# A change to a kernel

A Trainium2 kernel in Tile. Each change is traced through the code before it is run; then its result is given, and at the end why.

## The inputs

From the reference program:

~~~python
D_MODEL = 1024
BATCH = 1
SEQ = 256
DEPTH = 1
D_MIX = D_MODEL
HEAD_DIM = 64
NSA_HEADS = 8
NSA_KV_HEADS = 2
NSA_WIDTH = NSA_HEADS * HEAD_DIM
KV_W = NSA_KV_HEADS * HEAD_DIM
CONV_GROUPS = 8
CONV_WIDTH = D_MIX - NSA_WIDTH
CONV_K = 3
CMP_BLK = 32
CMP_STRIDE = 16
SEL_BLK = 64
SEL_TOPN = 8
WINDOW = 512
Q_BLK = 64
FORCE_SCORE = 1e4
REL_BUCKETS = 32
REL_MAX_DIST = 128
PEER_HEADS = 8
PEER_NKEYS = 128
PEER_EXPERTS = PEER_NKEYS * PEER_NKEYS
PEER_QDIM = 128
PEER_TOPK = 16
PEER_CHUNK = 128
EPS = 1e-6
IN_SIZES = (NSA_WIDTH, KV_W, KV_W, KV_W, KV_W, KV_W, KV_W, NSA_HEADS * 3,
            CONV_WIDTH, CONV_WIDTH, CONV_WIDTH)
IN_COLS = sum(IN_SIZES)
SPLIT_POINTS = tuple(int(v) for v in np.cumsum(IN_SIZES)[:-1])
ATT_HEADS = 8
ATT_HEAD_DIM = 128
ATT_WIDTH = ATT_HEADS * ATT_HEAD_DIM
MOBA_BLOCK = 256
MOBA_TOPK = 3
Q_CHUNK = 128
ROPE_THETA = 500000.0
ROPE_DIM = ATT_HEAD_DIM // 4
GDN_HEADS = 8
GDN_KDIM = 128
GDN_VDIM = 128
GDN_KWIDTH = GDN_HEADS * GDN_KDIM
def setup_inputs(seed=0):
    out = dict(first_inputs(seed))
    for name, value in second_inputs(seed + 1).items():
        if name != "x":
            out[name + "_2"] = value
    return out
def setup_inputs(seed=0):
    import zlib
    import numpy as np
    out = dict(_drawn_inputs(seed))
    spreads = {}
    factors = {'ln_ffn_g': 2.837, 'cmp_pe_k': 8.0, 'norm_attn_g': 3.153, 'norm_conv_g': 3.226}
    for name, (base, spread) in spreads.items():
        noise = np.random.default_rng([zlib.crc32(name.encode()), seed]).standard_normal(out[name].shape)
        drawn = base * np.exp(spread * noise) if base else spread * noise
        out[name] = __import__('jax').numpy.asarray(drawn.astype(out[name].dtype))
    for name, factor in factors.items():
        out[name] = (out[name] * factor).astype(out[name].dtype)
    return out
~~~

## The kernel

This version passes the check below. Parts that the changes do not touch are left out, as marked.

~~~python
import numpy as np
from contextlib import ExitStack
import concourse.bass as bass
import concourse.tile as tile
from concourse import mybir
from concourse._compat import with_exitstack
F32 = mybir.dt.float32
F32R = mybir.dt.float32r
F16 = mybir.dt.float16
I32 = mybir.dt.int32
U32 = mybir.dt.uint32
AF = mybir.ActivationFunctionType
ALU = mybir.AluOpType
AX = mybir.AxisListType
PSUM = bass.MemoryType.PSUM
# ... lines 16 to 19 left out
        self.eng, self.pool, self.order, self.n, self.tag = eng, pool, order, ahead, tag
# ... lines 21 to 36 left out
        self.eng = nc.vector
# ... lines 38 to 56 left out
class Robin:
    def __init__(self, width):
        self.active, self.queue, self.width = [], [], width
    def add(self, gen):
        self.queue.append(gen)
# ... lines 62 to 70 left out
    def drain(self):
        while self.step():
            pass
# ... lines 74 to 80 left out
def tile_block(ctx, tc, a, VEC, out):
    nc = tc.nc
    V, S, P, T = nc.vector, nc.scalar, nc.gpsimd, nc.tensor
    ctx.enter_context(tc.manual_schedule())
    const = ctx.enter_context(tc.tile_pool(reuse_waits="tile", name="const", bufs=1))
    raw = ctx.enter_context(tc.tile_pool(reuse_waits="tile", name="raw", bufs=4))
    spl = ctx.enter_context(tc.tile_pool(reuse_waits="tile", name="spl", bufs=3))
    act = ctx.enter_context(tc.tile_pool(reuse_waits="tile", name="act", bufs=1))
    mmp = ctx.enter_context(tc.tile_pool(reuse_waits="tile", name="mmp", bufs=2, space=PSUM))
    xT = act.tile([128, 8, 256], F32, name="xT")
    vec = const.tile([128, a["vec"].shape[1]], F32, name="vec")
    blobs = {"vec": vec}
    def vc(name, i=0, n=None):
        b, o, w = VEC[name]
        return blobs[b][:, o + i:o + i + (w - i if n is None else n)]
    cn = vc
    ones = const.tile([128, 128], F32, name="ones")
    epst = const.tile([128, 1], F32, name="epst")
    V.memset(ones, 1.0)
    V.memset(epst, EPS)
    hH = act.tile([128, 8, 256], F32R, name="hH")
    hL = act.tile([128, 8, 256], F32R, name="hL")
    modT = const.tile([128, 48], F32, name="modT")
    w1 = Loads(nc.sync, raw, [a["w1"][i] for i in range(a["w1"].shape[0])], 4, "raw")
    ws = Splits(nc, w1, spl, 2)
    ph1 = ExitStack()
    nsa = ph1.enter_context(tc.tile_pool(reuse_waits="tile", name="nsa", bufs=1))
    n2 = ph1.enter_context(tc.tile_pool(reuse_waits="tile", name="n2", bufs=2))
    mp = ExitStack()
    modp = mp.enter_context(tc.tile_pool(reuse_waits="tile", name="modp", bufs=1))
    modr = mp.enter_context(tc.tile_pool(reuse_waits="tile", name="modr", bufs=4))
# ... lines 112 to 121 left out
    def rstd_bc(parts, n, name, pool=n2):
        ps = mmp.tile([128, 256], F32, tag="mm", name="ss")
# ... lines 124 to 126 left out
        S.activation(r, ps, AF.Sqrt, bias=epst, scale=1.0 / n)
# ... lines 128 to 144 left out
    bias = nsa.tile([128, 8, 256], F32, name="bias")
# ... lines 146 to 155 left out
        V.tensor_scalar(t, src, scale, shift, op0=ALU.mult, op1=ALU.add)
# ... lines 157 to 163 left out
        for _ in range(min(n, len(pending))):
            mod_col(m2.next(), pending.pop(0))
            m2.fill()
    def unit_T():
        H, L = ws.next()
        ps = mmp.tile([128, 256], F32, tag="mm", name="pj")
        split3(nc, ps, [((H[:, 128 * k:128 * k + 128], L[:, 128 * k:128 * k + 128]), (hH[:, k], hL[:, k])) for k in range(8)])
        return ps
# ... lines 172 to 182 left out
    px = ph1.enter_context(tc.tile_pool(reuse_waits="tile", name="px", bufs=2, space=PSUM))
    def proj():
# ... lines 185 to 190 left out
        ps = [px.tile([128, 256], F32, tag=t, name="pv", bufs=1) for t in ("s1", "s0")]
        for u in range(2):
            H, L = ws.next()
            for tt in range(2):
                s = slice(128 * tt, 128 * tt + 128)
                for kk in range(4):
                    k = 4 * u + kk
                    cs = slice(256 * kk, 256 * kk + 256)
# ... lines 199 to 202 left out
        for tt in range(2):
# ... lines 204 to 206 left out
        for tt in range(2):
            pt = px.tile([128, 24], F32, tag="t", name="pg")
# ... lines 209 to 232 left out
    def compress():
        for i, (w2, pe) in enumerate((("wk2", "pek"), ("wv2", "pev"))):
            blk = n2.tile([128, 32, 15], F32, tag="blk", name="blk")
            src = kcT[:, i]
# ... lines 237 to 264 left out
    def cmp_attn():
        for tt in range(2):
# ... lines 267 to 274 left out
            for g in range(2):
                V.tensor_tensor(e[:, 4 * g:4 * g + 4], ps[g], vc("cbias", 128 * tt + 64 * g, 64).rearrange("p (h n) -> p h n", h=4), op=ALU.add)
            V.tensor_reduce(m, e, axis=AX.X, op=ALU.max)
            V.tensor_tensor(e, e, m.to_broadcast([128, 8, 16]), op=ALU.subtract)
            S.activation(e, e, AF.Exp)
            yield
            V.tensor_reduce(m, e, axis=AX.X, op=ALU.add)
            V.reciprocal(m, m)
            V.scalar_tensor_tensor(m, gN[:, tt].rearrange("p (h b) -> p h b", b=3)[:, :, 0:1], cn("rowm")[:, tt:tt + 1], m, ALU.mult, ALU.mult)
            V.tensor_tensor(e, e, m.to_broadcast([128, 8, 16]), op=ALU.mult)
            pt = px.tile([128, 128], F32, tag="t", name="ct")
            T.transpose(pt, e.rearrange("p h n -> p (h n)"), cn("ident"))
            yield
            S.copy(PcT[:, tt], pt)
    ops = {}
    def head(h):
# ... lines 291 to 295 left out
        T.matmul(s1, lhsT=qT[p0:p0 + 64, m, 128:256], rhs=ks, start=True, stop=True)
        T.matmul(s0, lhsT=qT[p0:p0 + 64, m, 0:128], rhs=ks.rearrange("p (b k) -> p b k", b=2)[:, :, 0:128], start=True, stop=True)
# ... lines 298 to 302 left out
        for b in range(2):
            V.tensor_tensor_reduce(e0[:, b], s0[:, 128 * b:128 * b + 128], bias[:, h, 128:256], 1.0, NEG, ALU.add, ALU.max, mx[:, b:b + 1])
            V.tensor_tensor_reduce(e1[:, b], s1[:, 256 * b:256 * b + 256], bias[:, h], 1.0, NEG, ALU.add, ALU.max, mx[:, 2 + b:3 + b])
        V.tensor_scalar(mx, mx, -1.0, None, op0=ALU.mult)
        yield
        for b in range(2):
            S.activation(e0[:, b], e0[:, b], AF.Exp, bias=mx[:, b:b + 1], accum_out=sm[:, b:b + 1])
            S.activation(e1[:, b], e1[:, b], AF.Exp, bias=mx[:, 2 + b:3 + b], accum_out=sm[:, 2 + b:3 + b])
        yield
        V.reciprocal(sm, sm)
# ... lines 313 to 319 left out
        for b in range(2):
            T.transpose(t0[:, b, 0:128], e0[:, b], cn("ident"))
            T.transpose(t0[:, b, 128:256], e1[:, b, 0:128], cn("ident"))
            T.transpose(t1[:, b], e1[:, b, 128:256], cn("ident"))
# ... lines 324 to 326 left out
        S.copy(p0t, t0)
# ... lines 328 to 333 left out
        for b in range(2):
            vs = lambda kt: vN[:, kt, 128 * b + 64 * g:128 * b + 64 * g + 64]
            last = (b == 1 and g == 1)
            T.matmul(o[p0:p0 + 64], lhsT=vs(0), rhs=p0t[:, b], start=False, stop=False, skip_group_check=True)
            T.matmul(o[p0:p0 + 64, 128:256], lhsT=vs(1), rhs=p1t[:, b], start=False, stop=last, skip_group_check=True)
        yield
        if g == 1:
            S.copy(oa[:, m], ops.pop(m))
# ... lines 342 to 360 left out
    rr.drain()
    V.tensor_tensor(modT[:, 16:48], modT[:, 16:48], vc("bmod", 16, 32), op=ALU.add)
    V.scalar_tensor_tensor(A2, modT[:, 32:40], 1.0, vc("lnffn"), ALU.add, ALU.mult)
    for half, src in ((1, oc), (0, oa)):
        sqm = n2.tile([128, 4, 256], F32, tag="sqm", name="sqm")
        S.activation(sqm, src, AF.Square)
        r = rstd_bc([sqm[:, k] for k in range(4)], 512, "rs")
        for k in range(4):
            t = n2.tile([128, 256], F32, tag="aff", name="aff")
            kk = 4 * half + k
            V.scalar_tensor_tensor(t, src[:, k], vc("nmix", kk, 1), r, ALU.mult, ALU.mult)
            S.copy(hH[:, kk], t)
            V.tensor_tensor(hL[:, kk], t, hH[:, kk].bitcast(F32), op=ALU.subtract)
    sq2 = nsa.tile([128, 8, 256], F32, tag="sq", name="sq2")
    for k in range(8):
        V.scalar_tensor_tensor(xT[:, k], unit_T(), modT[:, 16 + k:17 + k], xT[:, k], ALU.mult, ALU.add)
        S.activation(sq2[:, k], xT[:, k], AF.Square)
    rs2 = rstd_bc([sq2[:, k] for k in range(8)], 1024, "rs")
    for k in range(8):
        t = n2.tile([128, 256], F32, tag="aff", name="aff")
        t2 = n2.tile([128, 256], F32, tag="aff2", name="aff2")
        V.scalar_tensor_tensor(t, xT[:, k], A2[:, k:k + 1], rs2, ALU.mult, ALU.mult)
        V.tensor_scalar(t2, t, modT[:, 24 + k:25 + k], None, op0=ALU.add)
        S.copy(hH[:, k], t2)
        V.tensor_tensor(hL[:, k], t2, hH[:, k].bitcast(F32), op=ALU.subtract)
# ... lines 386 to 389 left out
    HALF = 64
# ... lines 391 to 393 left out
    NC = SEG[8] + 8
    pe_ = ExitStack()
    ou = ExitStack()
    pk_p = pe_.enter_context(tc.tile_pool(reuse_waits="tile", name="pk_p", bufs=1))
    actp = pe_.enter_context(tc.tile_pool(reuse_waits="tile", name="actp", bufs=NA + 2))
    wp = pe_.enter_context(tc.tile_pool(reuse_waits="tile", name="wp", bufs=2))
    gps = pe_.enter_context(tc.tile_pool(reuse_waits="tile", name="gps", bufs=2, space=PSUM))
    G = pk_p.tile([128, HALF, 256], F32, name="G")
# ... lines 402 to 404 left out
    V.tensor_copy(iota2, cn("iota").unsqueeze(2).to_broadcast([128, 128, 2]))
    ro = ExitStack()
    rp1 = ro.enter_context(tc.tile_pool(reuse_waits="tile", name="rp1", bufs=1))
    rp2 = ro.enter_context(tc.tile_pool(reuse_waits="tile", name="rp2", bufs=2))
    rps = ro.enter_context(tc.tile_pool(reuse_waits="tile", name="rps", bufs=1, space=PSUM))
    pk = [actp.tile([128, 2, 128], F32, tag="act", name="pk") for _ in range(4)]
    qp = [actp.tile([128, 256], F32, tag="act", name="qp") for _ in range(8)]
# ... lines 412 to 416 left out
    for half in range(2):
        j0 = half * HALF
        seq += [("u", j0 + j) for j in range(NA)]
        seq.append(("g", half))
        for j in range(HALF):
            seq.append(("v", j0 + j))
            if NA + j < HALF:
# ... lines 424 to 426 left out
    for h in range(8):
        S.copy(qp[h], unit_T())
    ul.fill()
    scs = {}
    def scores(tt):
        ts_ = slice(128 * tt, 128 * tt + 128)
# ... lines 433 to 439 left out
    def routing(tt):
        ts_ = slice(128 * tt, 128 * tt + 128)
# ... lines 442 to 460 left out
        cs = rp1.tile([128, 8, NC], F32, tag="cs", name="cs")
        ce = rp1.tile([128, 8, NC], F32, tag="ce", name="ce")
        for dst, src in ((cs, v16), (ce, xf)):
            for i in range(8):
                n = NA_SEG[i]
                V.tensor_tensor(dst[:, :, SEG[i]:SEG[i] + n], src[:, :, 1, 0:n], src[:, :, 0, i:i + 1].to_broadcast([128, 8, n]), op=ALU.add)
            V.tensor_tensor(dst[:, :, SEG[8]:NC], src[:, :, 0, 8:16], src[:, :, 1, 0:1].to_broadcast([128, 8, 8]), op=ALU.add)
# ... lines 468 to 471 left out
        for h in range(8):
            wk = rp2.tile([128, NC], F32, tag="wk", name="wk")
            a8, b8 = tv[:, h, 0:8], tv[:, h, 8:16]
            V.max(a8, cs[:, h])
            V.max_index(tx[:, h, 0:8], a8, cs[:, h])
            V.match_replace(wk, a8, cs[:, h], NEG)
# ... lines 478 to 483 left out
        V.tensor_tensor(gt, tv, tv[:, :, 0:1].to_broadcast([128, 8, 16]), op=ALU.subtract)
        S.activation(gt, gt, AF.Exp)
        yield 0.8
        ev = rp1.tile([128, 8, 16], F32, tag="ev", name="ev")
        for h in range(8):
            eq = rp2.tile([128, 16, NC], F32, tag="eq", name="eq")
            V.tensor_tensor(eq, cn("iota")[:, 0:NC].unsqueeze(1).to_broadcast([128, 16, NC]),
                            txf[:, h].unsqueeze(2).to_broadcast([128, 16, NC]), op=ALU.is_equal)
            P.tensor_tensor(eq, eq, ce[:, h].unsqueeze(1).to_broadcast([128, 16, NC]), op=ALU.mult)
# ... lines 493 to 496 left out
        V.tensor_reduce(sm, gt, axis=AX.X, op=ALU.add)
        V.reciprocal(sm, sm)
        V.tensor_tensor(gt, gt, sm.to_broadcast([128, 8, 16]), op=ALU.mult)
# ... lines 500 to 503 left out
        T.transpose(pe, ev.rearrange("p h k -> p (h k)"), cn("ident"))
        T.transpose(pg, gt.rearrange("p h k -> p (h k)"), cn("ident"))
# ... lines 506 to 512 left out
        r1 = rp1.tile([128, 128], F32, tag="r1", name="r1")
        V.tensor_scalar(r1, pg, GS, None, op0=ALU.mult)
        V.tensor_copy(gB[:, 0, ts_], r1)
        V.tensor_tensor(gB[:, 1, ts_], r1, gB[:, 0, ts_], op=ALU.subtract)
        yield 1.8
    def gates(half, tt):
        prev = None
        for b in range(16):
            t0 = 128 * tt + 8 * b
            A8 = wp.tile([128, 4, 128, 2], F16, tag="A8", name="A8")
            B8 = wp.tile([128, 4, HALF, 2], F16, tag="B8", name="B8")
            Bk = wp.tile([128, 2, 4, HALF, 2], F16, tag="Bk", name="Bk")
# ... lines 525 to 527 left out
            V.tensor_tensor(B8, iota2[:, HALF * half:HALF * half + HALF].unsqueeze(1).to_broadcast([128, 4, HALF, 2]), bc(iT[:, 1], HALF), op=ALU.is_equal)
            for k in range(2):
                V.tensor_tensor(Bk[:, k], B8, bc(gB[:, k], HALF), op=ALU.mult)
            ps = gps.tile([128, 8, HALF], F32, tag="g", name="gp")
# ... lines 532 to 534 left out
            if prev is not None:
                S.activation(G[:, :, prev[1]:prev[1] + 8], prev[0].rearrange("p t j -> p j t"), AF.Copy, scale=1.0 / GS)
            prev = (ps, t0)
            yield 1.9
        S.activation(G[:, :, prev[1]:prev[1] + 8], prev[0].rearrange("p t j -> p j t"), AF.Copy, scale=1.0 / GS)
    def aux0():
        scores(0)
        yield 0.5
        for tt in range(2):
            yield from routing(tt)
            yield from gates(0, tt)
    def aux1():
        for tt in range(2):
            yield from gates(1, tt)
    acts, wts = {}, {}
    def gated(j):
        w = wp2.tile([128, 256], F32, tag="w", name="w")
        V.tensor_tensor(w, acts.pop(j), G[:, j % HALF], op=ALU.mult)
        return w
    def parts(j, w):
        wh = wp2.tile([128, 256], F32R, tag="whh", name="whh")
        wl = wp2.tile([128, 256], F32R, tag="wll", name="wll")
        S.copy(wh, w)
        V.tensor_tensor(wl, w, wh.bitcast(F32), op=ALU.subtract)
        wts[j] = (wh, wl)
    aux = aux0()
    credit = 0.0
    for kind, j in seq:
        if kind == "u":
            us.eng = P if aux is not None else V
            H, L = us.next()
            ps = mmp.tile([128, 256], F32, tag="mm", name="au")
            split3(nc, ps, [((H[:, 128 * k:128 * k + 128], L[:, 128 * k:128 * k + 128]), (hH[:, k], hL[:, k])) for k in range(8)])
# ... lines 568 to 570 left out
            if aux is not None:
                credit += 2.75
                while credit > 0:
                    cost = next(aux, None)
                    if cost is None:
                        break
                    credit -= cost
        elif kind == "g":
            for _ in aux:
                pass
            if j == 0:
                ro.close()
                wp2 = pe_.enter_context(tc.tile_pool(reuse_waits="tile", name="wp2", bufs=2))
                outp = ou.enter_context(tc.tile_pool(reuse_waits="tile", name="outp", bufs=1, space=PSUM, side="right"))
                po = [outp.tile([128, 2, 256], F32, name=f"po{i}") for i in range(4)]
            aux = None
        else:
# ... lines 588 to 597 stand in the diff
                ks = slice(128 * k, 128 * k + 128)
                T.matmul(o, lhsT=H[:, ks], rhs=wh, start=(first and k % 2 == 0), stop=False, skip_group_check=True)
                T.matmul(o, lhsT=H[:, ks], rhs=wl, start=False, stop=False, skip_group_check=True)
                T.matmul(o, lhsT=L[:, ks], rhs=wh, start=False, stop=last, skip_group_check=True)
            if j == HALF - 1:
                aux = aux1()
# ... lines 604 to 612 stand in the diff
    blk2 = b2.tile([128, a["blk2"].shape[1]], F32, name="blk2")
    blobs["blk2"] = blk2
    nc.gpsimd.dma_start(blk2, a["blk2"])
    w2l = Loads(nc.sync, raw, [a["w2"][i] for i in range(a["w2"].shape[0])], 4, "raw")
    ws = Splits(nc, w2l, spl, 2)
# ... lines 618 to 626 stand in the diff
        V.scalar_tensor_tensor(xT[:, k], po[k // 2][:, k % 2], modT[:, 40 + k:41 + k], xT[:, k], ALU.mult, ALU.add)
        q1 = nmp.tile([128, 256], F32, tag="q1", name="q1")
        q2 = nmp.tile([128, 256], F32, tag="q2", name="q2")
        S.activation(q2, xT[:, k], AF.Square, scale=vc("lnfin", k, 1))
        S.activation(q1, xT[:, k], AF.Square)
        T.matmul(sB, lhsT=ones, rhs=q2, start=(k == 0), stop=(k == 7))
        T.matmul(sA, lhsT=ones, rhs=q1, start=(k == 0), stop=(k == 7))
    ou.close()
    qs = ctx.enter_context(tc.tile_pool(reuse_waits="tile", name="qs", bufs=2, space=PSUM))
    r1 = b2.tile([128, 256], F32, name="r1")
    r12 = nmp.tile([128, 256], F32, tag="r12", name="r12", bufs=1)
    V.tensor_scalar(r12, sA, EPS, 1024.0 * EPS * EPS, op0=ALU.mult, op1=ALU.add)
# ... lines 639 to 644 stand in the diff
        V.scalar_tensor_tensor(t, xT[:, k], wpre[:, k:k + 1], r12, ALU.mult, ALU.mult)
# ... lines 646 to 658 stand in the diff
    MA = b2.tile([128, 8, 2, 384], F32, name="MA")
    se = ExitStack()
    sep = se.enter_context(tc.tile_pool(reuse_waits="tile", name="sep", bufs=1))
    sel = sep.tile([128, 24, 128], F32R, name="sel")
    RH = sep.tile([128, 256], F32R, name="RH")
    RL = sep.tile([128, 256], F32R, name="RL")
    V.memset(R, 0.0)
    for i, r0 in enumerate((0, 32, 64)):
        P.tensor_copy(sel[:, 8 * i:8 * i + 8], cn("ident")[:, r0:r0 + 8].unsqueeze(2).to_broadcast([128, 8, 128]))
    dsc = ctx.enter_context(tc.tile_pool(name="dsc", bufs=1, space=bass.MemoryType.DRAM))
    dM = dsc.tile([128, 256], F32, name="dM")
    dU = dsc.tile([128, 256], F32, name="dU")
    dT = dsc.tile([128, 256], F32, name="dT")
# ... lines 672 to 687 stand in the diff
        V.reciprocal(z_, z_)
        yield
        V.tensor_tensor(z_, z_, u_, op=ALU.mult)
        V.tensor_tensor(z2, z_, z_, op=ALU.mult)
        yield
        V.tensor_scalar(p_, z2, 1.0 / 19.0, None, op0=ALU.mult)
        for d in (17.0, 15.0, 13.0, 11.0, 9.0, 7.0, 5.0, 3.0):
# ... lines 695 to 698 left out
        V.tensor_scalar(x_, x_, 0.0, None, op0=ALU.max)
        yield
        V.scalar_tensor_tensor(p_, p_, 2.0, x_, ALU.mult, ALU.add)
        V.tensor_scalar(p_, p_, ea, -1.0, op0=ALU.mult, op1=ALU.mult)
        yield
        for tt in range(2):
            s = slice(128 * tt, 128 * tt + 128)
            V.tensor_tensor_scan(R[0:8, s], ones[0:8], p_[:, s], 0.0, ALU.mult, ALU.add)
    ssq = qs.tile([128, 256], F32, tag="a", name="ssq")
    def conv_unit(ch):
        ps = unit_T()
        w = lambda j: vc("convw2", 4 * ch + j, 1)
        y = w3.tile([128, 256], F32, tag="y", name="y", bufs=3)
        S.activation(y, ps, AF.Copy, scale=w(3))
        for j in (2, 1, 0):
            d = 3 - j
# ... lines 715 to 723 stand in the diff
    def key_rows():
        S.activation(rr_, ssq, AF.Sqrt, bias=epst)
        V.reciprocal(rr_, rr_)
        V.tensor_copy(R[96:104], rr_[96:104])
        V.tensor_scalar(R[64:72], rr_[64:72], float(128 ** -0.5), None, op0=ALU.mult)
# ... lines 729 to 734 stand in the diff
            pt = qs.tile([128, 192], F32, tag="c", name="pt2")
            T.transpose(pt[:, 0:128], R[:, s], cn("ident"))
            T.transpose(pt[:, 128:160], bT[32:64, s], cn("ident")[32:64, 32:64])
            V.tensor_copy(RC[:, tt], pt[:, 0:128])
            V.tensor_copy(bC[:, tt], pt[:, 128:160])
        yield
    def gdn_head(h):
        gb = qs.tile([128, 256], F32, tag="a", name="gb")
        rb = qs.tile([128, 2, 256], F32, tag="b", name="rb")
        s1 = qs.tile([128, 2, 128], F32, tag="a", name="gs1")
        s0 = qs.tile([128, 2, 256], F32, tag="b", name="gs0")
# ... lines 746 to 748 left out
        T.matmul(s1, lhsT=kq[h][:, 0, 128:256], rhs=kq[h][:, :, 128:256], start=True, stop=True)
        T.matmul(s0, lhsT=kq[h][:, 0, 0:128], rhs=kq[h], start=True, stop=True)
        yield
        e = sep.tile([128, 3, 128], F32, tag="e", name="e", bufs=2)
        dc = w3.tile([128, 1], F32, tag="dc", name="dc")
        V.scalar_tensor_tensor(e[:, 0], gb[:, 0:128], RC[:, 0, h:h + 1], cn("mk"), ALU.subtract, ALU.add)
        V.scalar_tensor_tensor(e[:, 1], gb[:, 128:256], RC[:, 1, h:h + 1], cn("mk"), ALU.subtract, ALU.add)
        V.tensor_tensor(dc, gb[:, 127:128], RC[:, 0, h:h + 1], op=ALU.subtract)
        S.activation(e[:, 2], gb[:, 128:256], AF.Exp, bias=dc)
        S.activation(e[:, 0:2], e[:, 0:2], AF.Exp)
# ... lines 759 to 763 left out
        for c, src, tt in ((0, s0[:, :, 0:128], 0), (1, s1, 1), (2, s0[:, :, 128:256], 0)):
            cs = slice(128 * c, 128 * c + 128)
            V.scalar_tensor_tensor(MA[:, h, :, cs], src, RC[:, tt, 96 + h:97 + h], e2[:, :, cs], ALU.mult, ALU.mult)
        yield
    def v_head(h, vt):
        for tt in range(2):
            pt = qs.tile([128, 128], F32, tag="a", name="vt")
            T.transpose(pt, vt[:, 128 * tt:128 * tt + 128], cn("ident"))
            S.activation(bv[:, h, tt], pt, AF.Copy, scale=bC[:, tt, h:h + 1])
    inv = ExitStack()
    iv = {}
    def open_inv():
        small.close()
        se.close()
        iv["p"] = inv.enter_context(tc.tile_pool(reuse_waits="tile", name="ivp", bufs=1))
        iv["w"] = inv.enter_context(tc.tile_pool(reuse_waits="tile", name="ivw", bufs=2))
    def invert():
        for b in range(8):
            for tt in range(2):
                dst = bass.AP(tensor=dM.tensor, offset=dM.offset + 4096 * b + 256 * tt, ap=[[16, 16], [512, 8], [1, 16]])
                nc.sync.dma_start(dst, MA[16 * b:16 * b + 16, :, 0, 128 * tt + 16 * b:128 * tt + 16 * b + 16])
# ... lines 785 to 789 left out
        V.memset(Tt, 0.0)
        V.memset(Tt.rearrange("p a b -> p (a b)")[:, 0:256:17], 1.0)
        nc.sync.dma_start(D_.rearrange("p a b -> p (a b)"), dM)
        yield
        yield
        yield
        for i in range(1, 16):
# ... lines 797 to 803 stand in the diff
        nc.sync.dma_start(dT, Tn.rearrange("p a b -> p (a b)"))
        yield
        for d, m in ((dU, Um), (dT, Tm)):
            for b in range(8):
# ... lines 808 to 815 stand in the diff
                cl = iv["w"].tile([128, 2, 2, 128], F32, tag="cl", name="cl")
                for i in range(2):
                    P.tensor_tensor(cl[:, i], MA[:, 2 * q + i, 0, 0:256].rearrange("p (t d) -> p t d", t=2),
                                    vc("lv", 128 * l, 128).unsqueeze(1).to_broadcast([128, 2, 128]), op=ALU.mult)
                px_ = qs.tile([128, 2, 2, 128], F32, tag="a", name="lx")
                for i in range(4):
                    h, tt = 2 * q + i // 2, i % 2
                    T.matmul(px_[:, i // 2, tt], lhsT=cl[:, i // 2, tt], rhs=Tm[:, h, tt], start=True, stop=True)
                xs = iv["w"].tile([128, 2, 2, 128], F32, tag="xs", name="xs")
                S.copy(xs, px_)
                yield
                pu_ = qs.tile([128, 2, 2, 128], F32, tag="b", name="lu")
                for i in range(4):
                    h, tt = 2 * q + i // 2, i % 2
                    T.matmul(pu_[:, i // 2, tt], lhsT=xs[:, i // 2, tt], rhs=Um[:, h, tt], start=True, stop=True)
                if l < 2:
                    pt_ = qs.tile([128, 2, 2, 128], F32, tag="b", name="lt")
                    for i in range(4):
                        h, tt = 2 * q + i // 2, i % 2
                        T.matmul(pt_[:, i // 2, tt], lhsT=Um[:, h, tt], rhs=xs[:, i // 2, tt], start=True, stop=True)
# ... lines 836 to 842 stand in the diff
        T.matmul(p1, lhsT=Um[:, h, 0], rhs=bv[:, h, 0], start=True, stop=True)
        yield
        S.copy(uu[:, 0], p1)
        p2 = qs.tile([128, 128], F32, tag="b", name="p2")
        T.matmul(p2, lhsT=MA[:, h, 0, 256:384], rhs=uu[:, 0], start=True, stop=True)
        yield
        V.tensor_tensor(bv[:, h, 1], bv[:, h, 1], p2, op=ALU.subtract)
        p3 = qs.tile([128, 128], F32, tag="a", name="p3")
        T.matmul(p3, lhsT=Um[:, h, 1], rhs=bv[:, h, 1], start=True, stop=True)
        yield
        S.copy(uu[:, 1], p3)
        po_ = qs.tile([128, 256], F32, tag="b", name="po_")
# ... lines 855 to 858 left out
        q1 = w3.tile([128, 256], F32, tag="q1", name="q1", bufs=3)
        S.activation(q1, po_, AF.Square)
        V.scalar_tensor_tensor(zb[:, h], po_, vc("gnw"), zb[:, h], ALU.mult, ALU.mult)
        if h % 2 == 0:
            gss[h // 2] = qs.tile([128, 2, 256], F32, tag="c", name="gss")
        yield
        T.matmul(gss[h // 2][:, h % 2], lhsT=ones, rhs=q1, start=True, stop=True)
        if h % 4 == 3:
            yield
            for i in (h // 2 - 1, h // 2):
                r = iv["w"].tile([128, 2, 256], F32, tag="gr", name="gr")
# ... lines 870 to 875 stand in the diff
            sw = iv["w"].tile([32, 2, 256], F32, tag="sw", name="sw")
            V.stream_shuffle(sw, xs_[0:32], list(range(16, 32)) + list(range(16)))
            V.tensor_tensor(xs_[0:32], xs_[0:32], vc("rope", 0, 256)[0:32].unsqueeze(1).to_broadcast([32, 2, 256]), op=ALU.mult)
            yield
            P.tensor_tensor(sw, sw, vc("rope", 256, 256)[0:32].unsqueeze(1).to_broadcast([32, 2, 256]), op=ALU.mult)
            yield
            V.tensor_tensor(xs_[0:32], xs_[0:32], sw, op=ALU.add)
    sc2 = float(128 ** -0.5)
    def att_head(h):
        s = qs.tile([128, 384], F32, tag="c", name="as")
        T.matmul(s[:, 128:384], lhsT=qa[:, h, 128:256], rhs=ka[:, h], start=True, stop=True)
        T.matmul(s[:, 0:128], lhsT=qa[:, h, 0:128], rhs=ka[:, h, 0:128], start=True, stop=True)
        yield
        e = iv["w"].tile([128, 384], F32, tag="ae", name="ae", bufs=3)
        mx = w3.tile([128, 4], F32, tag="amx", name="amx", bufs=3)
        V.tensor_tensor_reduce(e[:, 0:128], s[:, 0:128], cn("mq"), 1.0, NEG, ALU.add, ALU.max, mx[:, 0:1])
        V.tensor_tensor(e[:, 256:384], s[:, 256:384], cn("mq"), op=ALU.add)
        V.tensor_copy(e[:, 128:256], s[:, 128:256])
        V.tensor_reduce(mx[:, 1:2], e[:, 128:384], axis=AX.X, op=ALU.max)
        V.tensor_scalar(mx[:, 0:2], mx[:, 0:2], -sc2, None, op0=ALU.mult)
        yield
        S.activation(e[:, 0:128], e[:, 0:128], AF.Exp, bias=mx[:, 0:1], scale=sc2, accum_out=mx[:, 2:3])
        S.activation(e[:, 128:384], e[:, 128:384], AF.Exp, bias=mx[:, 1:2], scale=sc2, accum_out=mx[:, 3:4])
        yield
        V.reciprocal(mx[:, 2:4], mx[:, 2:4])
        V.tensor_scalar(e[:, 0:128], e[:, 0:128], mx[:, 2:3], None, op0=ALU.mult)
        V.tensor_scalar(e[:, 128:384], e[:, 128:384], mx[:, 3:4], None, op0=ALU.mult)
        yield
        pt = qs.tile([128, 384], F32, tag="c", name="ap")
        for i in range(3):
            T.transpose(pt[:, 128 * i:128 * i + 128], e[:, 128 * i:128 * i + 128], cn("ident"))
        yield
        pT = iv["w"].tile([128, 384], F32, tag="apT", name="apT")
        S.copy(pT, pt)
        yield
        o = qs.tile([128, 256], F32, tag="c", name="ao")
        T.matmul(o, lhsT=va[:, 0, 128 * h:128 * h + 128], rhs=pT[:, 0:256], start=True, stop=False)
# ... lines 913 to 920 stand in the diff
    def silu_gate(z):
        ps = unit_T()
        t = w3.tile([128, 256], F32, tag="th", name="th")
        S.activation(t, ps, AF.Tanh, scale=0.5)
        V.scalar_tensor_tensor(z, t, 1.0, ps, ALU.add, ALU.mult)
    gd, at, misc = Robin(1), Robin(1), Robin(1)
    def slot(ng=1, na=1, nm=1):
        for r, n in ((gd, ng), (at, na), (misc, nm)):
# ... lines 929 to 958 stand in the diff
    gd.drain()
    open_inv()
    ws.eng = V
    gd.add(invert())
    at.add(rope(qa))
    at.add(rope(ka))
    for n in range(2):
        ps = [mmp.tile([128, 512], F32, tag="mm", name="pva") for _ in range(2)]
        for u in range(4):
            H, L = ws.next()
            for tt in range(2):
                s = slice(128 * tt, 128 * tt + 128)
                for kk in range(2):
                    k = 2 * u + kk
                    cs = slice(512 * kk, 512 * kk + 512)
                    T.matmul(ps[tt], lhsT=hH[:, k, s], rhs=H[:, cs], start=(k == 0), stop=False)
                    T.matmul(ps[tt], lhsT=hH[:, k, s], rhs=L[:, cs], start=False, stop=False)
                    T.matmul(ps[tt], lhsT=hL[:, k, s], rhs=H[:, cs], start=False, stop=(k == 7))
            slot(1, 2)
        for tt in range(2):
# ... lines 979 to 1058 stand in the diff
                s = slice(128 * tt, 128 * tt + 128)
# ... lines 1060 to 1082 stand in the diff
    u = w[:, cols].reshape(k, 128, n).transpose(1, 0, 2)
    if n < 128:
        u = np.concatenate([u, np.zeros((128, k, 128 - n), w.dtype)], axis=2)
    return u.reshape(128, k * 128)
def _n_units(w, c0, n):
    k = w.shape[0] // 128
    per = 1024 // n
# ... lines 1090 to 1099 left out
def _vec(blob, parts):
    off = 0
    for name, a in parts:
        VEC[name] = (blob, off, a.shape[1])
        off += a.shape[1]
    return np.concatenate([a.astype(np.float32, copy=False) for _, a in parts], axis=1)
def layout(inp):
    g = {k: np.asarray(v) for k, v in inp.items()}
    f32 = np.float32
    L = {}
    x = g["x"][0]
    L["xT"] = x.T.reshape(8, 128, 256).transpose(1, 0, 2).reshape(128, 2048)
    L["c"] = g["c"]
    L["wmod"] = g["w_mod"][0].T.reshape(48, 128, 1024)
    w = g["w_in"][0]
    r = np.arange
    o = dict(q=0, kc=512, vc=640, ks=768, vs=896, kw=1024, vw=1152, gt=1280, cb=1304, cc=1816, ch=2328)
    units = [_t_unit(w, r(o[n], o[n] + 128)) for n in ("kc", "vc", "ks", "kw")]
# ... lines 1118 to 1122 left out
    for i in range(4):
        for n in ("cc", "ch", "cb"):
# ... lines 1125 to 1132 left out
    L["w1"] = np.stack(units)
    u = g["peer_u"][0].reshape(128, 128, 8, 128)
    L["pu"] = u.transpose(1, 3, 2, 0).reshape(128, 128, 1024)
    L["pv"] = g["peer_v"][0].reshape(128, 128, 1024).transpose(1, 0, 2)
# ... lines 1137 to 1153 left out
    L["w2"] = np.stack(units)
    L["postw"] = g["post_norm_w_2"]
    pk = g["peer_keys"][0]
    L["pk"] = pk.transpose(1, 3, 0, 2).reshape(128, 1024)
# ... lines 1158 to 1160 left out
    L["cw1"] = np.stack([cw1(g["cmp_wk1"][0]), cw1(g["cmp_wv1"][0])])
# ... lines 1162 to 1171 left out
    L["rbias"] = rb.reshape(128, 2048)
# ... lines 1173 to 1179 left out
    parts = [
        ("bmod", _col(g["b_mod"][0])), ("lnmix", _col(g["ln_mix_g"][0])), ("lnffn", _col(g["ln_ffn_g"][0])),
        ("nmix", _col(pg)), ("convw", g["conv_w"][0][:, 0].reshape(3, 4, 128).transpose(2, 1, 0).reshape(128, 12)),
        ("lnfin", _col(g["ln_final_g"])), ("pre2", _col(g["pre_norm_w_2"][0])),
        ("gnw", _col(g["gdn_norm_w_2"][0])),
        ("convw2", g["conv_w_2"][0].reshape(4, 24, 128).transpose(2, 1, 0).reshape(128, 96)),
# ... lines 1186 to 1194 left out
    parts.append(("adt", al))
    con = [("ident", np.eye(128, dtype=f32)), ("iota", np.broadcast_to(np.arange(128, dtype=f32), (128, 128)))]
# ... lines 1197 to 1200 left out
    for mm in range(4):
        for gg in range(2):
            hm[:, mm, gg] = (hn // 16 == mm + 4 * gg)[:, None]
    rowm = (t >= 31).astype(f32).reshape(2, 128).T
    parts2 += [("rep", rep), ("hm", hm.reshape(128, 512)), ("rowm", rowm)]
    L["vec"] = _vec("vec", parts + con)
    L["nsav"] = _vec("nsav", parts2)
# ... lines 1208 to 1210 left out
    zk = np.zeros((128, 136), f32)
    zk[:, 40] = 1
    zk[:, 104] = 1
    zq = np.zeros((128, 136), f32)
    zq[:, 72] = 1
# ... lines 1216 to 1223 left out
    L["blk2"] = _vec("blk2", [("mk", mk), ("mq", mq), ("zk", zk), ("zq", zq), ("lv", np.concatenate(lv, axis=1)), ("rope", rope)])
    return {k: np.ascontiguousarray(v) for k, v in L.items()}
def kernel(**inputs):
    import concourse.bacc as _bacc
    from concourse.bass_utils import run_bass_kernel_spmd as _run
# ... lines 1229 to 1236 left out
~~~

## The check

Each version is built for the chip and then run in the instruction-level simulator with its race detector on. The run must end, and the outputs must be finite and agree with the reference within bounds. A version can fail by a data race, a semaphore race, a deadlock, NaN or inf, wrong values, a read of memory that it has not written, or a refusal by the build. The simulator fills memory that was never written with NaN and refuses most reads of bytes that still belong to an earlier tile. Tile gives a tile its slot at its first write; tiles of one tag take their slots in the order in which the code first writes them, while other ready work may be reordered; a deadlock over slots is found when the kernel is built. The race detector takes semaphore waits and drains, with what follows from them, as order. Queue order serves between TensorE's matmuls and transposes, except in the row-tile case below; on another engine it does not order a compute instruction's write after an earlier compute instruction's read, whatever the distance. It also counts as data races, when nothing orders them, two engines on one PSUM bank and 32-partition quadrant, reads included; two matmuls from different row tiles of one tiling mode into one bank and quadrant; and two Pool instructions in which different Q7 cores both read or both write the same 16 partitions, the cores being counted from each operand's start partition. A wait on an engine's compute instruction covers its earlier compute instructions. Most reads of SBUF or PSUM bytes last written under another tensor's name are refused, padding included.

## Change 1, to the kernel above

~~~diff
--- before.py
+++ after.py
@@ -588,10 +588,9 @@
             if j % HALF == 0:
                 parts(j, gated(j))
             wh, wl = wts.pop(j)
-            w = gated(j + 1) if (j + 1) % HALF else None
+            if (j + 1) % HALF:
+                parts(j + 1, gated(j + 1))
             H, L = us.next()
-            if w is not None:
-                parts(j + 1, w)
             first, last = j == 0, j == NK - 1
             for k in range(8):
                 o = po[k // 2][:, k % 2]
@@ -604,9 +603,9 @@
                 credit = 0.0
     pe_.close()
     b2 = ctx.enter_context(tc.tile_pool(reuse_waits="tile", name="b2", bufs=1))
-    ring = ctx.enter_context(tc.tile_pool(reuse_waits="tile", name="ring", bufs=8))
-    def big(name, dt=F32):
-        return ring.tile([128, 2048], dt, tag="big", name=name)
+    ring = ctx.enter_context(tc.tile_pool(reuse_waits="tile", name="ring", bufs=1))
+    def big(name, i, dt=F32):
+        return ring.tile([128, 2048], dt, tag=f"big{i}", name=name)
     def heads(t):
         return t.rearrange("p (h t) -> p h t", h=8)
     w3 = ctx.enter_context(tc.tile_pool(reuse_waits="tile", name="w3", bufs=2))
@@ -618,9 +617,11 @@
     ws.fill()
     wpre = b2.tile([128, 8], F32, name="wpre")
     V.tensor_tensor(wpre, vc("lnfin"), vc("pre2"), op=ALU.mult)
-    V.tensor_scalar(vc("convw2", 64, 32), vc("convw2", 64, 32), 0.5, None, op0=ALU.mult)
+    V.tensor_scalar(vc("convw2"), vc("convw2"), 0.5, None, op0=ALU.mult)
     nm = ExitStack()
     nmp = nm.enter_context(tc.tile_pool(reuse_waits="tile", name="nmp", bufs=3))
+    dum = b2.tile([128, 1], F32, name="dum")
+    S.activation(dum, epst, AF.Sqrt)
     sA = mmp.tile([128, 256], F32, tag="mm", name="sA")
     sB = mmp.tile([128, 256], F32, tag="mm", name="sB")
     for k in range(8):
@@ -639,6 +640,7 @@
     V.tensor_tensor(r12, r12, sB, op=ALU.add)
     S.activation(r12, r12, AF.Sqrt, scale=1.0 / 1024)
     S.activation(r1, sA, AF.Sqrt, bias=epst, scale=1.0 / 1024)
+    S.activation(dum, epst, AF.Tanh)
     V.reciprocal(r12, r12)
     for k in range(8):
         t = nmp.tile([128, 256], F32, tag="aff", name="aff")
@@ -646,13 +648,13 @@
         S.copy(hH[:, k], t)
         (P if k % 3 == 2 else V).tensor_tensor(hL[:, k], t, hH[:, k].bitcast(F32), op=ALU.subtract)
     nm.close()
-    kqr = [big("kqa").rearrange("p (h x t) -> p h x t", h=4, x=2), big("kqb").rearrange("p (h x t) -> p h x t", h=4, x=2)]
+    kqr = [big("kqa", 0).rearrange("p (h x t) -> p h x t", h=4, x=2), big("kqb", 1).rearrange("p (h x t) -> p h x t", h=4, x=2)]
     kq = [kqr[h // 4][:, h % 4] for h in range(8)]
-    qa, ka = heads(big("qa")), heads(big("ka"))
-    va = big("va").rearrange("p (t d) -> p t d", t=2)
-    Tm = big("Tm").rearrange("p (h t d) -> p h t d", h=8, t=2)
-    bv = big("bv").rearrange("p (h t d) -> p h t d", h=8, t=2)
-    Um = big("Um").rearrange("p (h t d) -> p h t d", h=8, t=2)
+    qa, ka = heads(big("qa", 2)), heads(big("ka", 3))
+    va = big("va", 4).rearrange("p (t d) -> p t d", t=2)
+    Tm = big("Tm", 5).rearrange("p (h t d) -> p h t d", h=8, t=2)
+    bv = big("bv", 6).rearrange("p (h t d) -> p h t d", h=8, t=2)
+    Um = big("Um", 7).rearrange("p (h t d) -> p h t d", h=8, t=2)
     R = b2.tile([128, 256], F32, name="R")
     RC = b2.tile([128, 2, 128], F32, name="RC")
     bC = b2.tile([128, 2, 32], F32, name="bC")
@@ -672,16 +674,18 @@
     small = ExitStack()
     sp = small.enter_context(tc.tile_pool(reuse_waits="tile", name="sp", bufs=1))
     rows = lambda nm: sp.tile([8, 256], F32, name=nm)
-    ps = unit_T()
     x_, u_, z_, z2, p_ = [rows(n) for n in ("x_", "u_", "z_", "z2", "p_")]
     bT = sp.tile([64, 256], F32, name="bT")
     ea = sp.tile([8, 1], F32, name="ea")
-    S.activation(bT[32:64], ps[32:64], AF.Tanh, scale=0.5)
-    S.activation(x_, ps[0:8], AF.Identity, bias=vc("adt", 1, 1)[0:8])
-    S.activation(u_, x_, AF.Abs)
-    S.activation(u_, u_, AF.Exp, scale=-1.0)
-    S.activation(ea, vc("adt", 0, 1)[0:8], AF.Exp)
+    V.tensor_copy(bT, unit_T()[0:64])
     def decay():
+        S.activation(x_, bT[0:8], AF.Identity, bias=vc("adt", 1, 1)[0:8])
+        S.activation(u_, x_, AF.Abs)
+        S.activation(u_, u_, AF.Exp, scale=-1.0)
+        yield
+        S.activation(bT[32:64], bT[32:64], AF.Tanh, scale=0.5)
+        S.activation(ea, vc("adt", 0, 1)[0:8], AF.Exp)
+        yield
         V.tensor_scalar(bT[32:64], bT[32:64], 0.5, 0.5, op0=ALU.mult, op1=ALU.add)
         V.tensor_scalar(z_, u_, 2.0, None, op0=ALU.add)
         yield
@@ -715,9 +719,12 @@
             V.scalar_tensor_tensor(y[:, d:256], ps[:, 0:256 - d], w(j), y[:, d:256], ALU.mult, ALU.add)
         return y
     late = []
-    def sum_sq(h, i, z, y):
+    def silu(dst, y):
+        th = w3.tile([128, 256], F32, tag="th", name="th")
+        S.activation(th, y, AF.Tanh)
+        V.scalar_tensor_tensor(dst, th, 1.0, y, ALU.add, ALU.mult)
+    def sum_sq(h, i, z):
         q1 = w3.tile([128, 256], F32, tag="q1", name="q1", bufs=3)
-        S.activation(kq[h][:, i], y, AF.Silu)
         S.activation(q1, kq[h][:, i], AF.Square)
         late.append(lambda: T.matmul(ssq, lhsT=vc(z, 8 - h, 128), rhs=q1, start=(h == 0 and i == 0), stop=(h == 7 and i == 1)))
     rr_ = sp.tile([128, 256], F32, name="rr_")
@@ -729,6 +736,7 @@
         V.tensor_tensor(R[32:40], rr_[32:40], bT[32:40], op=ALU.mult)
         S.copy(RH, R)
         V.tensor_tensor(RL, R, RH.bitcast(F32), op=ALU.subtract)
+        yield
         yield
         for tt in range(2):
             s = slice(128 * tt, 128 * tt + 128)
@@ -797,7 +805,7 @@
             pv_ = pr_[:, 0:i * i].rearrange("p (c j) -> p c j", c=i)
             V.tensor_tensor(pv_, Tt[:, 0:i, 0:i], D_[:, 0:i, i].unsqueeze(1).to_broadcast([128, i, i]), op=ALU.mult)
             V.tensor_reduce(Tt[:, 0:i, i], pv_, axis=AX.X, op=ALU.add, negate=True)
-            if i in (6, 10, 13):
+            if i in (7, 11):
                 yield
         V.tensor_copy(Tn, Tt.rearrange("p c j -> p j c"))
         nc.sync.dma_start(dU, Tt.rearrange("p a b -> p (a b)"))
@@ -808,8 +816,8 @@
                 dst = m.rearrange("p h t d -> p (h t) d")[16 * b:16 * b + 16, :, 16 * b:16 * b + 16]
                 src = bass.AP(tensor=d.tensor, offset=d.offset + 4096 * b, ap=[[16, 16], [256, 16], [1, 16]])
                 nc.sync.dma_start(dst, src)
-        yield
-        yield
+        for _ in range(4):
+            yield
         for l in range(3):
             for q in range(4):
                 hs = slice(2 * q, 2 * q + 2)
@@ -836,7 +844,7 @@
                     V.tensor_tensor(Tm[:, hs], Tm[:, hs], pt_, op=ALU.subtract)
                 V.tensor_tensor(Um[:, hs], Um[:, hs], pu_, op=ALU.subtract)
                 yield
-    gss = {}
+    gss, normed = {}, []
     def gdn_out(h):
         uu = iv["w"].tile([128, 2, 128], F32, tag="uu", name="uu", bufs=3)
         p1 = qs.tile([128, 128], F32, tag="a", name="p1")
@@ -870,6 +878,7 @@
                 S.activation(r, gss[i], AF.Sqrt, bias=epst, scale=1.0 / 128)
                 V.reciprocal(r, r)
                 V.tensor_tensor(zb[:, 2 * i:2 * i + 2], zb[:, 2 * i:2 * i + 2], r, op=ALU.mult)
+            normed.extend(range(h - 3, h + 1))
     def rope(x):
         for g in range(4):
             xs_ = x[:, 2 * g:2 * g + 2]
@@ -913,8 +922,8 @@
         T.matmul(o[:, 128:256], lhsT=va[:, 1, 128 * h:128 * h + 128], rhs=pT[:, 256:384], start=False, stop=True)
         yield
         V.tensor_tensor(za[:, h], za[:, h], o, op=ALU.mult)
-    def two_part(dst, src):
-        for h in range(8):
+    def two_part(dst, src, hs):
+        for h in hs:
             S.activation(dst[0][:, h], src[:, h], AF.Copy, scale=0.5)
             V.scalar_tensor_tensor(dst[1][:, h], src[:, h], 0.5, dst[0][:, h].bitcast(F32), ALU.mult, ALU.subtract)
             yield
@@ -929,30 +938,37 @@
             for _ in range(n):
                 r.step()
     misc.add(decay())
-    prev = None
-    for h in range(8):
-        for i, (ch, z) in enumerate(((8 + h, "zk"), (h, "zq"))):
-            ws.eng = V if (2 * h + i) % 3 == 2 else P
-            y = conv_unit(ch)
-            if late:
-                late.pop(0)()
-            if prev is not None:
-                sum_sq(*prev)
-            prev = (h, i, z, y)
-            slot()
+    prev = last = None
+    for n in range(18):
+        if n < 16:
+            h, i = n // 2, n % 2
+            ws.eng = V if n % 3 == 2 else P
+            y = conv_unit(8 * (1 - i) + h)
+        else:
+            S.copy(qa[:, n - 16], unit_T())
+        if late:
+            late.pop(0)()
+        if last is not None:
+            sum_sq(*last)
+        last = None
+        if prev is not None:
+            h_, i_, y_ = prev
+            silu(kq[h_][:, i_], y_)
+            last = (h_, i_, ("zk", "zq")[i_])
+        prev = (h, i, y) if n < 16 else None
+        slot()
     misc.drain()
-    sum_sq(*prev)
-    for h in range(8):
+    P.memset(Tm, 0.0)
+    P.memset(Um, 0.0)
+    for h in range(2, 8):
         S.copy(qa[:, h], unit_T())
-        if h == 0:
-            P.memset(Tm, 0.0)
-            P.memset(Um, 0.0)
+        if h == 2:
             for f in late:
                 f()
             gd.add(key_rows())
             for hh in range(8):
                 gd.add(gdn_head(hh))
-        slot(2)
+        slot(1 if h < 4 else 2)
     for h in range(8):
         S.copy(ka[:, h], unit_T())
         slot(2)
@@ -979,80 +995,91 @@
             S.copy(va[:, tt, 512 * n:512 * n + 512], ps[tt])
     at.drain()
     at.width = 3
+    za, zb = heads(big("za", 0)), heads(big("zb", 1))
+    for h in range(8):
+        at.add(att_head(h))
     prev = last = None
     for h in range(9):
         y = conv_unit(16 + h) if h < 8 else None
         if prev is not None:
-            th = w3.tile([128, 256], F32, tag="th", name="th")
             vt = w3.tile([128, 256], F32, tag="vt", name="vt")
-            S.activation(th, prev, AF.Tanh)
-            V.scalar_tensor_tensor(vt, th, 1.0, prev, ALU.add, ALU.mult)
+            silu(vt, prev)
             if last is not None:
                 v_head(h - 2, last)
             last = vt
         prev = y
         if h < 8:
-            slot(1, 0)
+            slot(1, int(h > 0))
     v_head(7, last)
-    za, zb = heads(big("za")), heads(big("zb"))
     for h in range(8):
         silu_gate(za[:, h])
-        at.add(att_head(h))
-        slot()
+        slot(2)
     for h in range(8):
         silu_gate(zb[:, h])
-        slot()
-    ga_, gb_ = heads(big("ga_")), heads(big("gb_"))
-    for h in range(8):
-        S.activation(ga_[:, h], unit_T(), AF.Tanh, scale=0.5)
-        slot()
+        slot(2)
     at.drain()
     gd.drain()
-    aH, aL = heads(big("aH", F32R)), heads(big("aL", F32R))
+    ga_, gb_ = heads(big("ga_", 2)), heads(big("gb_", 3))
+    aH, aL = heads(big("aH", 4, F32R)), heads(big("aL", 5, F32R))
     at.width = 1
-    at.add(two_part((aH, aL), za))
+    at.add(two_part((aH, aL), za, range(8)))
     gd.width = 3
     for h in range(8):
         gd.add(gdn_out(h))
-    for h in range(8):
-        S.activation(gb_[:, h], unit_T(), AF.Tanh, scale=0.5)
-        slot()
+    for g in (ga_, gb_):
+        for h in range(8):
+            S.activation(g[:, h], unit_T(), AF.Tanh, scale=0.5)
+            slot()
     at.drain()
     def branch(xh, xl):
         H, L = ws.next()
         ps = mmp.tile([128, 256], F32, tag="mm", name="br")
         split3(nc, ps, [((H[:, 128 * k:128 * k + 128], L[:, 128 * k:128 * k + 128]), (xh[:, k], xl[:, k])) for k in range(8)])
         return ps
+    V.reciprocal(r1, r1)
+    x3n = big("x3n", 0).rearrange("p (t d) -> p t d", t=2)
+    def transposed():
+        for k in range(8):
+            x3 = w3.tile([128, 256], F32, tag="vt", name="x3")
+            V.scalar_tensor_tensor(x3, xT[:, k], vc("lnfin", k, 1), r1, ALU.mult, ALU.mult)
+            yield
+            for tt in range(2):
+                pt = mmp.tile([128, 128], F32, tag="mm", name="xt")
+                T.transpose(pt, x3[:, 128 * tt:128 * tt + 128], cn("ident"))
+                S.copy(x3n[:, tt, 128 * k:128 * k + 128], pt)
+            yield
+    def split_b():
+        for h in range(8):
+            while h not in normed:
+                yield
+            yield from two_part((hH, hL), zb, [h])
+    at.add(transposed())
+    misc.add(split_b())
     for k in range(8):
         V.scalar_tensor_tensor(ga_[:, k], ga_[:, k], 1.0, branch(aH, aL), ALU.add, ALU.mult)
-        slot(2)
+        slot(2, 2, 2)
     gd.drain()
-    bH, bL = heads(big("bH", F32R)), heads(big("bL", F32R))
-    for _ in two_part((bH, bL), zb):
-        pass
+    misc.drain()
+    gd.drain()
+    at.drain()
+    mH, mL = heads(big("mH", 6, F32R)), heads(big("mL", 7, F32R))
     inv.close()
     fin = ctx.enter_context(tc.tile_pool(reuse_waits="tile", name="fin", bufs=2))
     postw = fin.tile([128, 1024], F32, name="postw", bufs=1)
     nc.gpsimd.dma_start(postw, bass.AP(tensor=a["postw"].tensor, offset=a["postw"].offset, ap=[[0, 128], [1, 1024]]))
-    V.reciprocal(r1, r1)
-    x3n = big("x3n").rearrange("p (t d) -> p t d", t=2)
     for k in range(8):
         t = w3.tile([128, 256], F32, tag="y", name="ob", bufs=3)
-        V.scalar_tensor_tensor(t, gb_[:, k], 1.0, branch(bH, bL), ALU.add, ALU.mult)
+        V.scalar_tensor_tensor(t, gb_[:, k], 1.0, branch(hH, hL), ALU.add, ALU.mult)
         V.tensor_tensor(t, t, ga_[:, k], op=ALU.add)
-        S.activation(hH[:, k], t, AF.Copy, scale=0.5)
-        V.scalar_tensor_tensor(hL[:, k], t, 0.5, hH[:, k].bitcast(F32), ALU.mult, ALU.subtract)
-        x3 = w3.tile([128, 256], F32, tag="q1", name="x3", bufs=3)
-        V.scalar_tensor_tensor(x3, xT[:, k], vc("lnfin", k, 1), r1, ALU.mult, ALU.mult)
-        pt = qs.tile([128, 2, 128], F32, tag="c", name="xt")
-        for tt in range(2):
-            T.transpose(pt[:, tt], x3[:, 128 * tt:128 * tt + 128], cn("ident"))
-        S.copy(x3n[:, :, 128 * k:128 * k + 128], pt)
-    pf = {}
+        S.activation(mH[:, k], t, AF.Copy, scale=0.5)
+        V.scalar_tensor_tensor(mL[:, k], t, 0.5, mH[:, k].bitcast(F32), ALU.mult, ALU.subtract)
     st = fin.tile([128, 2, 2], F32, name="st")
+    rf = fin.tile([128, 2], F32, name="rf")
+    pw = {}
+    S.activation(dum, epst, AF.Sqrt)
     for n in range(2):
-        for tt in range(2):
-            pf[tt, n] = qs.tile([128, 512], F32, tag="ab"[n], name="pf")
+        pf = [qs.tile([128, 512], F32, tag="ab"[n], name="pf") for _ in range(2)]
+        ns = slice(512 * n, 512 * n + 512)
         for u in range(4):
             H, L = ws.next()
             for tt in range(2):
@@ -1060,23 +1087,23 @@
                 for kk in range(2):
                     k = 2 * u + kk
                     cs = slice(512 * kk, 512 * kk + 512)
-                    T.matmul(pf[tt, n], lhsT=hH[:, k, s], rhs=H[:, cs], start=(k == 0), stop=False)
-                    T.matmul(pf[tt, n], lhsT=hH[:, k, s], rhs=L[:, cs], start=False, stop=False)
-                    T.matmul(pf[tt, n], lhsT=hL[:, k, s], rhs=H[:, cs], start=False, stop=(k == 7))
+                    T.matmul(pf[tt], lhsT=mH[:, k, s], rhs=H[:, cs], start=(k == 0), stop=False)
+                    T.matmul(pf[tt], lhsT=mH[:, k, s], rhs=L[:, cs], start=False, stop=False)
+                    T.matmul(pf[tt], lhsT=mL[:, k, s], rhs=H[:, cs], start=False, stop=(k == 7))
         for tt in range(2):
             jk = fin.tile([128, 512], F32, tag="jk", name="jk")
-            S.activation(jk, pf[tt, n], AF.Square, accum_out=st[:, tt, n:n + 1])
-    rf = fin.tile([128, 2, 1], F32, name="rf")
-    V.tensor_tensor(rf, st[:, :, 0:1], st[:, :, 1:2], op=ALU.add)
-    S.activation(rf, rf, AF.Sqrt, bias=epst, scale=1.0 / 1024)
-    V.reciprocal(rf, rf)
+            S.activation(jk, pf[tt], AF.Square, accum_out=st[:, tt, n:n + 1])
+            pw[tt, n] = fin.tile([128, 512], F32, tag=f"pw{tt}{n}", name="pw", bufs=1)
+            V.tensor_tensor(pw[tt, n], pf[tt], postw[:, ns], op=ALU.mult)
     for tt in range(2):
+        r = rf[:, tt:tt + 1]
+        V.tensor_tensor(r, st[:, tt, 0:1], st[:, tt, 1:2], op=ALU.add)
+        S.activation(r, r, AF.Sqrt, bias=epst, scale=1.0 / 1024)
+        V.reciprocal(r, r)
         for n in range(2):
-            fo = fin.tile([128, 512], F32, tag="fo", name="fo")
-            s = slice(512 * n, 512 * n + 512)
-            V.scalar_tensor_tensor(fo, pf[tt, n], rf[:, tt], postw[:, s], ALU.mult, ALU.mult)
-            V.tensor_tensor(fo, fo, x3n[:, tt, s], op=ALU.add)
-            nc.sync.dma_start(out[128 * tt:128 * tt + 128, s], fo)
+            ns = slice(512 * n, 512 * n + 512)
+            V.scalar_tensor_tensor(pw[tt, n], pw[tt, n], r, x3n[:, tt, ns], ALU.mult, ALU.add)
+            nc.sync.dma_start(out[128 * tt:128 * tt + 128, ns], pw[tt, n])
 def _t_unit(w, cols):
     k = w.shape[0] // 128
     n = len(cols)
~~~

### Trace

1. The hunks, in order.
- (a) Expert loop: `parts(j + 1, gated(j + 1))` moves ahead of `us.next()`; tags `w`, `whh`, `wll`.
- (b) Ring: one tag with 8 bufs becomes tags `big0`..`big7` with 1 buf each.
- (c) All 96 `convw2` columns are halved; `dum` [128,1] is added with Sqrt and Tanh writes.
- (d) `decay`: `bT` is copied from PSUM rows 0:64 and the activations move into the generator.
- (e) `silu` by Tanh; `sum_sq` loses its Silu; `key_rows` and `invert` change their yields.
- (f) `normed`, and `two_part` takes `hs`.
- (g) The conv/qa loop runs 18 trips; the memsets of `Tm`/`Um` move.
- (h) `att_head` is queued before `za` is filled.
- (i) Gates, `transposed` (tag `mm`, `vt`), `split_b` into `hH`/`hL`, and `mH`/`mL`.
- (j) Tail: `pf` in a list, four `pw` tiles, in-place finish.

2. Hunk (a). At trip j, `whh` holds j, and j+1 takes the slot of j-1. The matmuls of j-1 are already emitted, and their weights came from an earlier `us.next()`. The vector queue can therefore wait on them without a cycle. At j = 63 the condition is false and `parts(64, ...)` runs at its own trip, as before.

3. Hunk (b), each tag's second user against the first user's last reader:
- `za` on big0 and `zb` on big1 follow `kqa`/`kqb`. The printed readers are `gdn_head` and `sum_sq`, all emitted before `open_inv()`.
- `ga_` (2), `gb_` (3), `aH` (4) and `aL` (5) follow `qa`, `ka`, `va`, `Tm`. Both `at.drain()` and `gd.drain()` stand just above them.
- `mH` (6) and `mL` (7) follow `bv` and `Um`, read by `gdn_out`; `gd.drain()` precedes.
- `x3n` (0) follows `za`, read last by `two_part(... za, range(8))`, which `at.drain()` ends.
The total stays 8 × 8 KiB. Four lines of `gdn_out` (855-858) are left out.

4. Hunks (c) and (e), values. With y = x/2, `(tanh(y)+1)*y` equals silu(x). Channels 0..15 now go through `silu`, and 16..23 already used this form, so every halved channel has a matching Tanh. `dum` is written by ScalarE from `epst`, which was memset, and no one reads it.

5. Hunk (d). Is every byte of `bT` written before its reads? `V.tensor_copy(bT, unit_T()[0:64])` covers 64 partitions × 256. `x_` reads rows 0:8, then Tanh reads rows 32:64, then the 0.5/0.5 affine follows. `key_rows` reads `bT[32:40]` only after `misc.drain()`. `ea` is written in the second stage and used far later in the same generator. The unit order is unchanged, since this unit is still taken first.

6. Hunk (g), by hand.
- n=0: conv channel 8, prev=(0,0).
- n=1: channel 0; silu of (0,0) gives last.
- n=2: channel 9; `sum_sq(0,0)` appends to late; silu of (0,1).
- n=3: late is popped, which is the `start=True` matmul.
- n=15: channel 7.
- n=16: qa[:,0]; `sum_sq(7,0)`; silu of (7,1).
- n=17: qa[:,1]; pops (7,0); `sum_sq(7,1)`.
Then at h == 2 `for f in late` issues (7,1) with `stop=True`, before `key_rows` is queued. Channels 8,0,9,1,... then qa 0..7 match the former weight order. `y` lives two trips with bufs=3, and `q1` two trips with bufs=3.

7. Hunk (h). Can `att_head` multiply `za[:, h]` before `silu_gate` writes it? `att_head` has seven yields: scores, max, exp, normalise, transposes, copy, o. The multiply is its eighth advance. `slot(1, int(h > 0))` advances at for h=1..7, seven times. The eighth advance comes in the slot after `silu_gate(za[:, 0])`, so head 0 is on time exactly.

8. Heads 1 and 2 depend on how `Robin.step` admits; its lines are left out. If all three entered at once, `za[:,1]` would be read unwritten. The printed passing code bears on this: `gd.width = 3` with eight `gdn_out` queued together, each writing `p1` under qs tag "a" (2 slots) and reading it only after a yield. Filling three at once would write a third `p1` before any reader of the first is emitted, a slot deadlock at build, so the three do not all enter in one step, and admission is likely one per step. Head 1 then multiplies at advance 9, after `silu_gate(za[:, 1])`, and head 2 at advance 10. Head 3 enters at advance 9 at the earliest and multiplies at 16, after all of `za`.

9. PSUM slots of tag "c" with this stagger. At advance 7 head 1 still holds `pt` and head 0 takes `o`: two. Head 1 then copies `pt` out and head 2 takes its own: two. At advance 9 head 1 frees `o`, head 2 takes `o`, and head 3 takes `s`: two. `invert` uses "a" and "b". `v_head` takes "a" and evacuates at once, and `px_` is copied before its yield. No slot cycle appears.

10. Hunk (e), yields in `invert`. They only move issue points. `Tm`/`Um` memsets come before `gd.add(invert())`, and the DMA dependencies are on named tiles.

11. Hunk (i). `normed.extend(range(h - 3, h + 1))` at h=3 gives 0..3, where pairs i=0,1 were just scaled; h=7 gives 4..7. `split_b` therefore reads finished `zb`. It overwrites `hH`/`hL`, whose last readers are the gate units of `gb_`, all emitted earlier. `gd.drain()` precedes `misc.drain()`, so the waiting loop ends. `transposed` has 16 yields. Its `pt` takes "mm" and is copied at once, and `branch` also consumes its tile in the same statement. `r1` is inverted once, before its use. Moving these transposes off tag "c" leaves `gss` both slots.

12. Hunk (j). `pf` takes "a" twice and then "b" twice; qs 6 banks plus mmp 2 make 8. ScalarE and VectorE both read one `pf` bank; Tile serializes a same-bank pair of two engines within a tensor. `pw = pf * postw` has one PSUM input. Then `pw * r + x3n` equals the old formula. `r` is [128,1]. `fin` holds postw 4, jk 4 and pw 8 KiB, about 16 KiB. The printed ivw tags alone (cl 4, xs 4, gr 4, sw 4, uu 3, ae 4.5, apT 3) release more than that.

13. Weighing: no fault was found. The riskiest access is the `za[:, h]` multiply in `att_head`. It is closed by `slot(1, int(h > 0))` together with staggered admission, which was inferred from the `gdn_out` tag "a" use. The forecast is a pass, with some risk left in the unseen `Robin.step`.

Verdict before the run: it passes the check (chance of passing: 86 in 100).

### Result

The version passed the check.

## Why change 1 passed

A near version read memory that it had not written, or went out of bounds:

~~~text
RuntimeError: Attempt to read data for sbuf tensor za_15142 (id: 2149) accessed memory that's potentially conflicting with
  - kqa_13371 (line 608, id: 1919)
~~~

From that version to this one:

~~~diff
--- before.py
+++ after.py
@@ -1010,5 +1010,5 @@
         prev = y
         if h < 8:
-            slot()
+            slot(1, int(h > 0))
     v_head(7, last)
     for h in range(8):
~~~

The most fragile access is `V.tensor_tensor(za[:, h], za[:, h], o, op=ALU.mult)`, because the eight `att_head` generators are now queued before any `silu_gate(za[:, h])` runs. An `att_head` has seven yields, so its multiply falls on its eighth advance. In the third conv loop `slot(1, int(h > 0))` gives `at` no step at h = 0 and one step at each of h = 1..7, which is seven. The eighth comes from the `slot(2)` that follows `silu_gate(za[:, 0])`.

The near version used `slot()`, whose default `na=1` gives eight steps. Head 0 then multiplied at h = 7, before `za` had any write. Its message names that read: `za_15142` against `kqa_13371`. The two share bytes because `big("kqa", 0)` and `big("za", 0)` use one tag with one buffer. The deciding rule comes from the check's text and the message: most reads of bytes that still belong to an earlier tile are refused, and this one was.

Heads 1 and 2 are safe only if each enters at least one step after the head before it, so that they multiply no earlier than advances 9 and 10, after `za[:, 1]` and `za[:, 2]`. `Robin.step` is not printed. The pass supports that spacing, since three heads entering together would read `za[:, 1]` unwritten.

On a chip. No chip run of this version is shown, and a pass in the simulator leaves that open.

The trace in hindsight. Step 7 decided it: seven yields, seven steps in the conv loop, the eighth after `silu_gate(za[:, 0])`. The near version's message confirms the count from the other side, with eight steps and a read of unwritten `za`. Step 8 rested on a left-out line, `Robin.step`, and on a guess about `gdn_out`: the slot deadlock from three `p1` tiles was not run. The pass supports its conclusion of staggered entry, though not that argument for it. The tag "c" count in step 9 depends on the same spacing.

To carry over. When generators are queued before the code that first writes a tile they update, count their yields against the steps given before that write, for the first head and for each head admitted behind it.
